# A change to a kernel

A Trainium2 kernel in Tile. Each change is traced through the code before it is run; then its result is given, and at the end why.

## The inputs

From the reference program:

~~~python
D_MODEL = 1024
BATCH = 1
SEQ = 256
DEPTH = 1
CHUNK = 64
RET_HEADS = 4
RET_HEAD_DIM = D_MODEL // 8
RET_WIDTH = RET_HEADS * RET_HEAD_DIM
POOL_WINDOWS = (2, 4, 8, 16)
POOL_GROUPS = len(POOL_WINDOWS)
POOL_GROUP_DIM = D_MODEL // 8
POOL_WIDTH = POOL_GROUPS * POOL_GROUP_DIM
MIX_WIDTH = RET_WIDTH + POOL_WIDTH
IN_WIDTH = 4 * RET_WIDTH + POOL_WIDTH
D_FF = ((8 * D_MODEL // 3 + 127) // 128) * 128
CONV_WIDTH = 3
ROPE_BASE = 10000.0
LN_EPS = 1e-5
RMS_EPS = 1e-6
DEEPNORM_ALPHA = (2.0 * DEPTH) ** 0.25
DEEPNORM_BETA = (8.0 * DEPTH) ** -0.25
Q_BLOCK = 128
HG_HEADS = 8
HG_DK = 128
HG_DV = D_MODEL // HG_HEADS
HG_KW = HG_HEADS * HG_DK
HG_VW = HG_HEADS * HG_DV
FOX_HEADS = 8
FOX_DH = 128
FOX_W = FOX_HEADS * FOX_DH
MEM_LEN = 256
MEM_HEADS = 4
MEM_DH = D_MODEL // MEM_HEADS
D_FF_2 = 2816
N_BRANCH = 2
EPS = 1e-6
IN_SPLITS = [HG_KW, HG_KW, HG_VW, HG_VW, FOX_W, FOX_W, FOX_W, FOX_HEADS, N_BRANCH * D_MODEL]
IN_COLS = sum(IN_SPLITS)
def setup_inputs(seed=0):
    out = dict(first_inputs(seed))
    for name, value in second_inputs(seed + 1).items():
        if name != "x":
            out[name + "_2"] = value
    return out
def setup_inputs(seed=0):
    import zlib
    import numpy as np
    out = dict(_drawn_inputs(seed))
    spreads = {}
    factors = {'conv_b': 8.0, 'b_gate_2': 8.0, 'ffn2_pre_g_2': 3.106, 'ffn2_post_g_2': 4.236}
    for name, (base, spread) in spreads.items():
        noise = np.random.default_rng([zlib.crc32(name.encode()), seed]).standard_normal(out[name].shape)
        drawn = base * np.exp(spread * noise) if base else spread * noise
        out[name] = __import__('jax').numpy.asarray(drawn.astype(out[name].dtype))
    for name, factor in factors.items():
        out[name] = (out[name] * factor).astype(out[name].dtype)
    return out
~~~

## The kernel

This version passes the check below. Parts that the changes do not touch are left out, as marked.

~~~python
from contextlib import ExitStack
import concourse.bass as bass
import concourse.tile as tile
from concourse import mybir
from concourse._compat import with_exitstack
F32 = mybir.dt.float32
F32R = mybir.dt.float32r
U8 = mybir.dt.uint8
AF = mybir.ActivationFunctionType
ALU = mybir.AluOpType
MULT, ADD, SUB, MIN, MAX = ALU.mult, ALU.add, ALU.subtract, ALU.min, ALU.max
D = 1024
T = 256
KD = 8
NFF = 22
LN_EPS = 1e-5
RMS_EPS = 1e-6
ALPHA = 2.0 ** 0.25
RING = 8
RAW = 11
SLOTS = 52
COLS = [
    ("pool_scale", 4), ("ln1_g", 8), ("ln1_b", 8), ("conv_w0", 22), ("conv_w1", 22), ("conv_w2", 22),
    ("conv_b", 22), ("ln2_g", 8), ("ln2_b", 8), ("f1_pre", 8), ("f1_post", 8), ("mix_pre", 8),
    ("lb0", 8), ("lb1", 8), ("hg_g", 8), ("b_gate", 16), ("mix_post", 8), ("mem_pre", 8),
    ("mem_kv", 8), ("mem_post", 8), ("f2_pre", 8), ("f2_post", 8), ("fox_b", 1),
]
ROWS = ["ln1_g", "ln1_b", "ln2_g", "ln2_b", "f1_post", "mix_post", "mem_post", "f2_post"]
COL = {}
_n = 0
for _name, _w in COLS:
    COL[_name] = _n
    _n += _w
NCOL = _n
TAB = [("fmask", 256), ("ident", 128), ("sel", 8)]
TAB1 = [("ropeC", 256), ("ropeS", 256), ("dt", 1024), ("win", 1536)]
TOFF = {}
_n = 0
for _name, _w in TAB:
    TOFF[_name] = (_n, _w)
    _n += _w
NTAB = _n
for _name, _w in TAB1:
    TOFF[_name] = (_n, _w)
    _n += _w
NTAB1 = _n
LEVELS = (0, 1, 2, 4, 8, 16)
MOFF = [0, 128, 192, 256, 320, 384, 448]
FILL1, FILL2, FILL3, FILL4 = ["k"] * 4, ["k"] * 4, ["v"] * 2, ["v"] * 2
FILLS1, FILLS2, FILLS3, FILLS4 = (12, 4, 4, 4), (12, 4, 4, 4), (18, 4, 4, 4), (18, 4, 4, 4)
def make_plan():
    plan = []
    cnt = {}
    def add(name, n=1):
        for _ in range(n):
            plan.append((name, cnt.setdefault(name, 0)))
            cnt[name] += 1
    def fill(kinds):
        for k in kinds:
            add("mk") if k == "k" else add("mv", 2)
    add("p", 4)
    add("v", 4)
    for _ in range(4):
        add("q"), add("k")
    add("g", 4)
    add("wo1", 8)
    fill(FILL1)
    for _ in range(NFF):
        add("gate0"), add("val0")
    add("down0", NFF)
    fill(FILL2)
    for _ in range(NFF):
        add("gate1"), add("up1")
    add("down1", NFF)
    fill(FILL3)
    add("ia", 8)
    for _ in range(8):
        add("fa"), add("qa")
    for g in range(2):
        add("vb", 4)
        for _ in range(4):
            add("kb"), add("qb")
    add("gt", 8)
    add("brb", 8)
    add("gt", 8)
    add("ga", 8)
    add("bra", 8)
    add("wo2", 8)
    fill(FILL4)
    add("mq", 8)
    add("mo", 8)
    for _ in range(NFF):
        add("gate2"), add("up2")
    add("down2", NFF)
    return plan
PLAN = make_plan()
NP = len(PLAN)
class Stream:
    def __init__(self, nc, w, raw_p, ring_p):
        self.nc, self.w, self.raw_p, self.ring_p = nc, w, raw_p, ring_p
        self.raw = {}
        self.parts = {}
        self.n_dma = self.n_hi = self.n_split = self.n_take = self.n_done = 0
    def _dma(self):
        t = self.raw_p.tile([128, 1024], F32, tag="w", name="raw")
        self.nc.sync.dma_start(out=t, in_=self.w[self.n_dma])
        self.raw[self.n_dma] = t
        self.n_dma += 1
    def _hi(self):
        if self.n_hi == self.n_dma:
            self.prefetch()
        hi = self.ring_p.tile([128, 1024], F32R, tag="hi", name="whi")
        self.nc.scalar.copy(out=hi, in_=self.raw[self.n_hi])
        self.parts[self.n_hi] = hi
        self.n_hi += 1
    def _lo(self):
        i = self.n_split
        if self.n_hi <= i:
            self._hi()
        lo = self.raw_p.tile([128, 1024], F32R, tag="w", name="wlo")
        self.nc.vector.tensor_sub(out=lo, in0=self.raw.pop(i), in1=self.parts[i])
        self.parts[i] = (self.parts[i], lo)
        self.n_split += 1
        self.prefetch()
    def prefetch(self):
        while self.n_dma < min(NP, self.n_done + RAW - 1):
            self._dma()
    def take(self, name):
        i = self.n_take
        assert PLAN[i][0] == name, (i, PLAN[i], name)
        while self.n_split <= i:
            self._lo()
        self.n_take += 1
        return self.parts[i]
    def done(self, n=1):
        for _ in range(n):
            del self.parts[self.n_done]
            self.n_done += 1
    def pump(self, lag=1, most=None):
        if most is None:
            most = 1 if self.n_hi - self.n_take >= RING - 2 else 2
        while most and self.n_hi < min(NP, self.n_done - lag + RING):
            self._hi()
            most -= 1
        self.flush(1)
    def flush(self, keep=0):
        while self.n_split < self.n_hi - keep:
            self._lo()
@with_exitstack
def tile_model(ctx: ExitStack, tc: tile.TileContext, w, xT, xt, memT, memt, cols, rows, tabs, masks, wpool, wfb, out):
    nc = tc.nc
    PE, ACT, DVE = nc.tensor, nc.scalar, nc.vector
    const = ctx.enter_context(tc.tile_pool(name="const", bufs=1))
    raw_p = ctx.enter_context(tc.tile_pool(name="raw", bufs=RAW))
    ring_p = ctx.enter_context(tc.tile_pool(name="ring", bufs=RING))
    act_p = ctx.enter_context(tc.tile_pool(name="act", bufs=SLOTS))
    t1_p = ctx.enter_context(tc.tile_pool(name="t1", bufs=10))
    sm_p = ctx.enter_context(tc.tile_pool(name="sm", bufs=8))
    acc_p = ctx.enter_context(tc.tile_pool(name="acc", bufs=5, space=bass.MemoryType.PSUM))
    att_p = ctx.enter_context(tc.tile_pool(name="att", bufs=2, space=bass.MemoryType.PSUM))
    st_p = ctx.enter_context(tc.tile_pool(name="st", bufs=1, space=bass.MemoryType.PSUM))
    ctx.enter_context(tc.manual_schedule())
    def slot(name, dt=F32, shape=(128, 2, 256)):
        return act_p.tile(list(shape), dt, tag="u2", name=name)
    def t1(name="t1", dt=F32):
        return t1_p.tile([128, 256], dt, tag="t1", name=name)
    def small(name, n=2):
        return sm_p.tile([128, n], F32, tag="sm", name=name)
    def acc():
        return acc_p.tile([128, 512], F32, tag="acc", name="acc")
    def att():
        return att_p.tile([128, 512], F32, tag="att", name="att")
    class Act:
        def __init__(self, name, n, dt=F32, lazy=True):
            self.name, self.dt, self.t = name, dt, [None] * ((n + 1) // 2)
        def __getitem__(self, k):
            if self.t[k // 2] is None:
                self.t[k // 2] = slot(f"{self.name}{k // 2}", self.dt)
            return self.t[k // 2][:, k % 2, :]
        def pair(self, k):
            self[2 * k]
            return self.t[k]
    class HL:
        def __init__(self, name, n):
            self.h, self.l = Act(name + "h", n, F32R), Act(name + "l", n, F32R)
        def __getitem__(self, k):
            return self.h[k], self.l[k]
    c_sb = const.tile([128, NCOL], F32, name="c_sb")
    tab = const.tile([128, NTAB], F32, name="tab")
    mk_sb = const.tile([128, MOFF[-1]], U8, name="mk_sb")
# ... lines 191 to 194 left out
    wfb_sb = const.tile([128, 64], F32, name="wfb_sb")
    ones = const.tile([128, 1], F32, name="ones")
    eps = const.tile([128, 4], F32, name="eps")
    dummy = const.tile([128, 1], F32, name="dummy")
    sel = const.tile([40, 8], F32R, name="sel")
    onerow = const.tile([8, 256], F32, name="onerow")
    lb = const.tile([128, 2, 8], F32, name="lb")
    a_buf = [const.tile([128, 3, 2, 128], F32, name=f"a_buf{i}") for i in range(2)]
    def col(name, i):
        return c_sb[:, COL[name] + i:COL[name] + i + 1]
    def tb(name):
        a, n = TOFF[name]
        return tab[:, a:a + n]
    ident = tb("ident")
    EPS_LN, EPS_RMS, EPS_HALF = eps[:, 0:1], eps[:, 1:2], eps[:, 2:3]
    ws = Stream(nc, w, raw_p, ring_p)
    def mm3(out, wp, ws_, xp, start, stop):
        wh, wl = ws_(wp[0]), ws_(wp[1])
        PE.matmul(out=out, lhsT=wh, rhs=xp[0], start=start, stop=False)
        PE.matmul(out=out, lhsT=wh, rhs=xp[1], start=False, stop=False)
        PE.matmul(out=out, lhsT=wl, rhs=xp[0], start=False, stop=stop)
    def mm3i(out, xp, xs, wp, ws_, start, stop):
        xh, xl = xs(xp[0]), xs(xp[1])
        wh, wl = ws_(wp[0]), ws_(wp[1])
        PE.matmul(out=out, lhsT=xh, rhs=wh, start=start, stop=False)
        PE.matmul(out=out, lhsT=xh, rhs=wl, start=False, stop=False)
        PE.matmul(out=out, lhsT=xl, rhs=wh, start=False, stop=stop)
    def ksl(k):
        return lambda t: t[:, k * 128:(k + 1) * 128]
    def tok(a):
        return slice(a * 128, (a + 1) * 128)
    def project(name, hl, ps=None):
        wp = ws.take(name)
        ps = ps if ps is not None else acc()[:, 0:256]
        for k in range(KD):
            mm3(ps, wp, ksl(k), hl[k], k == 0, k == KD - 1)
        ws.done()
        return ps
    def project_i(name, hl, before_k=None, after=None):
        ps = [acc(), acc()]
        for p in range(4):
# ... lines 236 to 249 left out
        return ps
    def wave(names, hl, before_k=None, order=range(KD), K=KD):
        wps = [ws.take(n) for n in names]
        pss = [acc() for _ in names]
        order = list(order)
        for j, k in enumerate(order):
            if before_k:
                before_k(k)
            for wp, ps in zip(wps, pss):
                mm3(ps[:, 0:256], wp, ksl(k), hl[k], j == 0, j == K - 1)
        ws.done(len(names))
        return [ps[:, 0:256] for ps in pss]
    def project_t(name, hl, K, evac, late, order=None, before=None):
        n = K // 2
        for half in range(2):
            ps = [acc(), acc()]
            def part(p, wp, a):
                for kk in range(2):
                    k = 2 * (order[p] if order else p) + kk
                    mm3i(ps[a], hl[k], lambda t: t[:, tok(a)], wp, lambda t: t[:, kk * 512:(kk + 1) * 512],
                         p + kk == 0, 2 * p + kk == K - 1)
            m = n - late * half
            for p in range(m):
                if before and half == 0:
                    before(p)
                wp = ws.take(name)
                for a in range(2):
                    part(p, wp, a)
                ws.done()
                ws.pump()
            wps = [ws.take(name) for _ in range(m, n)]
            for a in range(2):
                for p, wp in enumerate(wps, m):
                    part(p, wp, a)
                evac(half, a, ps[a])
            ws.done(n - m)
    bg, bg2 = [], []
    def run_bg(q):
        if q:
            g = q.pop(0)
            try:
                next(g)
                q.insert(min(len(q), 1), g)
            except StopIteration:
                pass
    def tick(n=1):
        for q in (bg, bg2):
            for _ in range(n):
                run_bg(q)
    def step(n=1):
        ws.pump()
        tick(n)
    def drain_bg():
        while bg or bg2:
            tick()
    def tok_sum(st, c, parts):
        for a in range(2):
            for j, p in enumerate(parts):
                PE.matmul(out=st[:, c + a:c + a + 1], lhsT=p[:, tok(a)], rhs=ones, start=j == 0,
                          stop=j == len(parts) - 1)
    def bcast(out, v):
        for a in range(2):
            PE.matmul(out=out[:, tok(a)], lhsT=v[:, a:a + 1].to_broadcast([128, 128]), rhs=ident, start=True,
                      stop=True)
    def rstd_tok(st, c, scale, eps_ap, name, n=2):
        r = small(name, n)
        ACT.activation(out=r, in_=st[:, c:c + n], func=AF.Sqrt, scale=scale, bias=eps_ap)
        DVE.reciprocal(out=r, in_=r)
        return r
    class Presum:
        def __init__(self, n, name):
            self.s, self.first, self.pend, self.name = None, None, None, name
        def add(self, a):
            if self.first is None:
                self.first = a
                return
            if self.pend is not None:
                if self.s is None:
                    self.s = t1(self.name)
                    DVE.tensor_add(out=self.s, in0=self.first, in1=self.pend)
                else:
                    DVE.tensor_add(out=self.s, in0=self.s, in1=self.pend)
            self.pend = a
        def parts(self):
            return [self.s, self.pend]
    behind = []
    def catch_up():
        while behind:
            behind.pop(0)()
    def hilo(hl, k, src):
        ACT.copy(out=hl.h[k], in_=src)
        behind.append(lambda: DVE.tensor_sub(out=hl.l[k], in0=src, in1=hl.h[k]))
    def square_sum(src, to):
        junk = slot("sq", shape=(128, 512))
        ACT.activation(out=junk, in_=src, func=AF.Square, accum_out=to)
    def rstd2(ss, a, scale, eps_ap):
        r = small("rt", 1)
        DVE.tensor_add(out=r, in0=ss[:, 2 * a:2 * a + 1], in1=ss[:, 2 * a + 1:2 * a + 2])
        ACT.activation(out=r, in_=r, func=AF.Sqrt, scale=scale, bias=eps_ap)
        DVE.reciprocal(out=r, in_=r)
        return r
    def row_pair(name):
        t = [slot(f"{name}{h}", shape=(128, 512)) for h in range(2)]
        for h in range(2):
            i = ROWS.index(name)
            nc.gpsimd.dma_start(out=t[h], in_=rows[i, h * 512:(h + 1) * 512].partition_broadcast(128))
        return t
    def turn(src, j):
        ps = att()
        for kk in range(2):
            for a in range(2):
                PE.transpose(ps[:, kk * 256 + a * 128:kk * 256 + (a + 1) * 128],
                             src[a, j // 2][:, tok((2 * j + kk) % 4)], ident)
        return [ps[:, 0:256], ps[:, 256:512]]
    def turns(src, make, fills):
        for j in range(4):
            fill(fills[j])
            for kk, v in enumerate(turn(src, j)):
                make(2 * j + kk, v)
        fill_rest()
        fill_late()
        ws.pump(1, 4)
        ws.flush()
    memhl = HL("mem", 8)
    mem_k = Act("mk", 8)
    mem_v = [[slot(f"mv{g}", shape=(128, 512)) for g in range(2)] for _ in range(0)]
    mem_vt = {}
    memR = {}
    filler = {"g": None}
    lazy = []
    nmk = [0]
    nmv = [0]
    def fill_gen(kinds):
        late = None
        for i, kind in enumerate(kinds):
            ps = acc() if i % 2 else att()
            if kind == "k":
                f = nmk[0]
                nmk[0] += 1
                wp = ws.take("mk")
                for k in range(KD):
                    mm3(ps[:, 0:256], wp, ksl(k), memhl[k], k == 0, k == KD - 1)
                    if k == 4 and late:
                        late()
                    if k < KD - 1:
                        yield
                ws.done()
                def late(ps=ps, f=f):
                    ACT.copy(out=mem_k[f], in_=ps[:, 0:256])
                    lazy.append(lambda: DVE.tensor_mul(out=mem_k[f], in0=mem_k[f], in1=memR["bc"]))
            else:
                c = nmv[0]
                nmv[0] += 1
                wps = [ws.take("mv"), ws.take("mv")]
                mem_vt[c] = slot(f"mv{c}")
                for a in range(2):
                    for k in range(KD):
                        mm3i(ps[:, a * 256:(a + 1) * 256], memhl[k], lambda t: t[:, tok(a)], wps[k // 4],
                             lambda t: t[:, (k % 4) * 256:(k % 4 + 1) * 256], k == 0, k == KD - 1)
                        if a == 0 and k == 4 and late:
                            late()
                        if a == 0 or k < KD - 1:
                            yield
                ws.done(2)
                def late(ps=ps, vt=mem_vt[c]):
                    for b in range(2):
                        ACT.mul(vt[:, b, :], ps[:, b * 256:(b + 1) * 256], memR["tok"][:, b:b + 1])
            yield
        filler["late"] = late
    def fill_late():
        f = filler.pop("late", None)
        if f:
            f()
    def fill_start(kinds):
        ws.pump(1, 8)
        ws.flush()
        filler["g"] = fill_gen(kinds)
    def fill(n):
        g = filler["g"]
        while g is not None and n:
            try:
                next(g)
            except StopIteration:
                filler["g"] = g = None
            n -= 1
    def fill_rest():
        fill(10 ** 6)
    x = Act("x", 8)
    for j in range(4):
        nc.scalar.dma_start(out=x.pair(j), in_=xT[:, j * 512:(j + 1) * 512])
    X = {}
    ws.prefetch()
    nc.gpsimd.dma_start(out=c_sb, in_=cols)
# ... lines 443 to 457 left out
    def preload(func):
        ACT.activation(out=dummy, in_=ones, func=func)
    warm = const.tile([128, 512], F32R, name="warm")
    DVE.memset(warm.bitcast(F32), 0.0)
    wps = att()
    for _ in range(14):
        PE.matmul(out=wps, lhsT=warm[:, 0:128], rhs=warm, start=True, stop=True)
    hl = HL("x0", 8)
    def x_parts(k):
        if k % 2 == 0:
            j = k // 2
            ACT.copy(out=hl.h.pair(j), in_=x.pair(j))
            DVE.tensor_sub(out=hl.l.pair(j), in0=x.pair(j), in1=hl.h.pair(j))
    def after_p():
        ws.pump()
# ... lines 473 to 487 left out
    def rope(ps, out):
        sw = slot("sw")
        for p0, p1 in ((0, 64), (64, 0)):
            ACT.copy(out=sw[p0:p0 + 64], in_=ps[p1:p1 + 64])
        cs, sn = (rope_sb[:, i:i + 1, :].to_broadcast([128, 2, 256]) for i in range(2))
        DVE.tensor_mul(out=out, in0=ps, in1=cs)
        DVE.tensor_mul(out=sw, in0=sw, in1=sn)
        DVE.tensor_add(out=out, in0=out, in1=sw)
    def retention(h, qk):
# ... lines 497 to 512 left out
        st = st_p.tile([128, 512], F32, tag="st", name="st")
# ... lines 514 to 516 left out
        st = st_p.tile([128, 512], F32, tag="st", name="st")
# ... lines 518 to 534 left out
    mem_ss = const.tile([128, 4], F32, name="mem_ss")
    def mem_prep():
        for k in range(8):
            g = col("mem_kv", k)
            ACT.mul(memhl.h[k], mem_in[k], g)
            if k % 2:
                j = k // 2
                ACT.activation(out=mem_tok[j], in_=mem_tok[j], func=AF.Square, accum_out=mem_ss[:, j:j + 1])
                yield
            DVE.scalar_tensor_tensor(out=memhl.l[k], in0=mem_in[k], scalar=g, in1=memhl.h[k], op0=MULT, op1=SUB)
    def mem_scale():
        r = const.tile([128, 2], F32, name="memRt")
        DVE.tensor_add(out=r, in0=mem_ss[:, 0:4:2], in1=mem_ss[:, 1:4:2])
        ACT.activation(out=r, in_=r, func=AF.Sqrt, scale=1.0 / D, bias=EPS_RMS)
        DVE.reciprocal(out=r, in_=r)
        memR["tok"] = r
    def mem_bcast():
        st = st_p.tile([128, 512], F32, tag="st", name="st")
        bcast(st[:, 0:256], memR["tok"])
        memR["bc"] = const.tile([128, 256], F32, name="memRb")
        ACT.copy(out=memR["bc"], in_=st[:, 0:256])
# ... lines 556 to 577 left out
        ps = acc()
# ... lines 579 to 597 left out
    class Ln:
        def __init__(self, name):
            self.z, self.st = {}, small("lnst", 4 * 6)
            self.rows = row_pair(name + "_g"), row_pair(name + "_b")
        def evac(self, h, a, ps):
            z = self.z[a, h] = slot("z", shape=(128, 512))
            DVE.scalar_tensor_tensor(out=z, in0=X[a, h], scalar=ALPHA, in1=ps, op0=MULT, op1=ADD)
            i = 2 * a + h
            DVE.bn_stats(out=self.st[:, 6 * i:6 * i + 6], in_=z)
            if h:
                mv, r = small("lnmv"), small("lnr")
                DVE.bn_aggr(out=mv, in_=self.st[:, 12 * a:12 * a + 12])
                ACT.activation(out=r[:, 0:1], in_=mv[:, 1:2], func=AF.Sqrt, scale=1.0, bias=EPS_LN)
                DVE.reciprocal(out=r[:, 0:1], in_=r[:, 0:1])
                DVE.scalar_tensor_tensor(out=r[:, 1:2], in0=mv[:, 0:1], scalar=-1.0, in1=r[:, 0:1], op0=MULT, op1=MULT)
                for hh in range(2):
                    z = self.z[a, hh]
                    DVE.tensor_scalar(out=z, in0=z, scalar1=r[:, 0:1], scalar2=r[:, 1:2], op0=MULT, op1=ADD)
        def to_x(self, a, h):
            DVE.tensor_mul(out=X[a, h], in0=self.z[a, h], in1=self.rows[0][h])
            DVE.tensor_add(out=X[a, h], in0=X[a, h], in1=self.rows[1][h])
    def affine_parts(hl, k, v, g, b):
        z = t1("hz")
        ACT.activation(out=z, in_=v, func=AF.Identity, scale=g, bias=b)
        ACT.copy(out=hl.h[k], in_=z)
        DVE.tensor_sub(out=hl.l[k], in0=z, in1=hl.h[k])
    preload(AF.Sqrt)
    ln = Ln("ln1")
    project_t("wo1", mixin, KD, ln.evac, 2, order=[2, 3, 0, 1])
    fill_start(FILL1)
    mem_scale()
    preload(AF.Silu)
    hl = HL("h", 8)
    turns(ln.z, lambda k, v: affine_parts(hl, k, v, col("ln1_g", k), col("ln1_b", k)), FILLS1)
    for a in range(2):
        for h in range(2):
            lazy.append(lambda a=a, h=h, ln=ln: ln.to_x(a, h))
    hid = HL("hid0", NFF)
    def conv_gate(f, pg):
        h = t1("ch")
        ACT.activation(out=h, in_=pg, func=AF.Identity, scale=col("conv_w2", f), bias=col("conv_b", f))
        catch_up()
        DVE.scalar_tensor_tensor(out=h[:, 1:256], in0=pg[:, 0:255], scalar=col("conv_w1", f), in1=h[:, 1:256],
                                 op0=MULT, op1=ADD)
        DVE.scalar_tensor_tensor(out=h[:, 2:256], in0=pg[:, 0:254], scalar=col("conv_w0", f), in1=h[:, 2:256],
                                 op0=MULT, op1=ADD)
        ACT.activation(out=h, in_=h, func=AF.Silu)
        return h
    def conv_val(f, h, pv):
        DVE.tensor_mul(out=h, in0=h, in1=pv)
        hilo(hid, f, h)
        ws.pump()
        if f == 4:
            mem_bcast()
        if f > 4 and lazy:
            lazy.pop(0)()
    pss = wave(["gate0", "val0"] * 2, hl)
    for f in range(2):
# ... lines 656 to 675 left out
    ln = Ln("ln2")
    gb = const.tile([128, 2, 8], F32, name="gb")
# ... lines 678 to 682 left out
        def __init__(self, name, scale=1.0):
            self.rows, self.f, self.scale = row_pair(name), {}, scale
            self.ss, self.sx = small("pss", 4), small("psx", 4)
        def evac(self, h, a, ps):
            f = self.f[a, h] = slot("f", shape=(128, 512))
            square_sum(ps, self.ss[:, 2 * a + h:2 * a + h + 1])
            DVE.tensor_mul(out=f, in0=ps, in1=self.rows[h])
            if h:
                r = rstd2(self.ss, a, self.scale / D, EPS_RMS if self.scale == 1.0 else EPS_HALF)
                for hh in range(2):
                    DVE.scalar_tensor_tensor(out=X[a, hh], in0=self.f[a, hh], scalar=r, in1=X[a, hh], op0=MULT, op1=ADD)
                    self.after(hh, a)
        def after(self, h, a):
            square_sum(X[a, h], self.sx[:, 2 * a + h:2 * a + h + 1])
    class PostN(Post):
        def __init__(self, name, scale=1.0):
            super().__init__(name, scale)
            self.xn = {}
        def after(self, h, a):
            super().after(h, a)
            if h:
                r = rstd2(self.sx, a, 1.0 / D, EPS_RMS)
                for hh in range(2):
                    z = self.xn[a, hh] = slot("xn", shape=(128, 512))
                    DVE.tensor_scalar_mul(out=z, in0=X[a, hh], scalar1=r)
    def scaled_parts(hl, k, v, g):
        ACT.mul(hl.h[k], v, g)
        DVE.scalar_tensor_tensor(out=hl.l[k], in0=v, scalar=g, in1=hl.h[k], op0=MULT, op1=SUB)
    def rms_row(sx):
        r = small("rr2")
        DVE.tensor_add(out=r, in0=sx[:, 0:4:2], in1=sx[:, 1:4:2])
        ACT.activation(out=r, in_=r, func=AF.Sqrt, scale=1.0 / D, bias=EPS_RMS)
        DVE.reciprocal(out=r, in_=r)
        st = st_p.tile([128, 512], F32, tag="st", name="st")
        bcast(st[:, 0:256], r)
        return st[:, 0:256]
    def to_sbuf(row):
        b = t1_p.tile([128, 256], F32, tag="rbc", name="rbc", bufs=2)
        ACT.copy(out=b, in_=row)
        return b
    def swiglu(names, hl, sums):
        hid = HL("hid", NFF)
        gate, up = names
        pss = wave([gate, up] * 2, hl)
        row = rms_row(sums())
        preload(AF.Silu)
        row = to_sbuf(row)
        def gate_evac(pg):
            catch_up()
            g = t1("sw_g")
            DVE.tensor_mul(out=g, in0=pg, in1=row)
            ACT.activation(out=g, in_=g, func=AF.Silu)
            return g
        def up_evac(f, g, pu):
            u = t1("sw_u")
            DVE.tensor_mul(out=u, in0=pu, in1=row)
            DVE.tensor_mul(out=u, in0=u, in1=g)
            hilo(hid, f, u)
            ws.pump()
            if f > 4 and lazy:
                lazy.pop(0)()
        pg = project(gate, hl)
        for f in range(2):
            g = gate_evac(pss[2 * f])
            ws.pump(1, 1)
            up_evac(f, g, pss[2 * f + 1])
        g = gate_evac(pg)
        ws.pump()
        up_evac(2, g, project(up, hl))
        for f in range(3, NFF):
            g = gate_evac(project(gate, hl))
            ws.pump()
            up_evac(f, g, project(up, hl))
        catch_up()
        return hid
    fill_start(FILL2)
    hl = HL("h", 8)
    turns(ln.z, lambda k, v: affine_parts(hl, k, v, gb[:, 0, k:k + 1], gb[:, 1, k:k + 1]), FILLS2)
    def sums():
        sx = small("sx", 4)
        for a in range(2):
            for h in range(2):
                ln.to_x(a, h)
                square_sum(X[a, h], sx[:, 2 * a + h:2 * a + h + 1])
        return sx
    hid = swiglu(("gate1", "up1"), hl, sums)
    preload(AF.Sqrt)
    post = PostN("f1_post", 4.0)
    project_t("down1", hid, NFF, post.evac, 3)
    fill_start(FILL3)
    hl = HL("h", 8)
    turns(post.xn, lambda k, v: scaled_parts(hl, k, v, col("mix_pre", k)), FILLS3)
    preload(AF.Sigmoid)
    oa = Act("oa", 8)
    oa_rms = Presum(8, "poa")
    i_sb = {}
    hg_done = []
    def hgrn(hp, qa, ka, fa):
        A = a_buf[hp % 2]
        tt = slot("tt", shape=(128, 512))
        Tm, off = fa.rearrange("p h t -> p (h t)"), 0
        iv = i_sb[hp // 2]
        def odd(v, m):
            return v.rearrange("p n (j two c) -> p n j two c", two=2, c=m)[:, :, :, 1, :]
        def level_mm(m):
            n = 64 if m else 128
            s = att()[:, 0:4 * n].rearrange("p (g c) -> p g c", c=n)
            for t in range(2):
                for h in range(2):
                    q = qa[:, h:h + 1, tok(t)]
                    PE.matmul(out=s[:, 2 * t + h, :], lhsT=ka[:, h, tok(t)], rhs=odd(q, m)[:, 0] if m else q[:, 0],
                              start=True, stop=True)
            return s
        Ad = A[:, 0:2].rearrange("p t h c -> p (t h) c")
        def merge(s, m):
            li = LEVELS.index(m)
            mk = mk_sb[:, MOFF[li]:MOFF[li + 1]].unsqueeze(1).to_broadcast([128, 4, MOFF[li + 1] - MOFF[li]])
            if m == 0:
                DVE.copy_predicated(Ad, mk, s)
            else:
                DVE.copy_predicated(odd(Ad, m), mk.rearrange("p n (j c) -> p n j c", c=m),
                                    s.rearrange("p n (j c) -> p n j c", c=m))
# ... lines 805 to 856 left out
    def mix_step(rate=0.8):
        ws.pump()
        credit["h"] += rate
        if credit["h"] >= 1.0:
            credit["h"] -= 1.0
            run_bg(bg)
        run_bg(bg2)
    wfb_h = const.tile([128, 64], F32R, name="wfb_h")
    wfb_l = const.tile([128, 64], F32R, name="wfb_l")
# ... lines 866 to 868 left out
        qa, ka, fa = slot("qa"), slot("ka"), slot("fa")
# ... lines 870 to 884 left out
    chl = const.tile([40, 256], F32R, name="chl")
# ... lines 886 to 905 left out
        vb = vb_sb[h // 4]
# ... lines 907 to 962 left out
        ps = project("gt", hl)
# ... lines 964 to 979 left out
        ps = project("gt", hl)
# ... lines 981 to 986 left out
    def u_make(h):
        catch_up()
        DVE.scalar_tensor_tensor(out=sgs[h], in0=oa[h], scalar=col("hg_g", h), in1=sgs[h], op0=MULT, op1=MULT)
        hilo(u, h, sgs[h])
# ... lines 991 to 993 left out
    for h in range(8):
        ps = project("ga", hl)
        if h == 0:
            st = st_p.tile([128, 512], F32, tag="st", name="st")
# ... lines 998 to 1010 left out
    for f in (6, 7):
        DVE.tensor_mul(out=gates[f], in0=gates[f], in1=row)
    y = HL("y", 8)
    def y_evac(f, pa):
        DVE.tensor_mul(out=gates[f], in0=pa, in1=gates[f])
        DVE.tensor_add(out=gates[f], in0=gates[f], in1=yb[f])
        catch_up()
        hilo(y, f, gates[f])
    ws.flush()
    pss = wave(["bra"] * 2, u)
    for f in range(2):
        y_evac(f, pss[f])
        ws.pump()
    for f in range(2, 8):
        y_evac(f, project("bra", u))
        ws.pump()
    catch_up()
    preload(AF.Sqrt)
    post = PostN("mix_post")
    project_t("wo2", y, KD, post.evac, 2)
    fill_start(FILL4)
    hl = HL("h", 8)
    turns(post.xn, lambda k, v: scaled_parts(hl, k, v, col("mem_pre", k)), FILLS4)
    preload(AF.Exp)
    mq = Act("mq", 8)
    mo_in = HL("moi", 8)
    att_done = []
    def mem_att(h):
        sc = att()
        for a in range(2):
            for e in range(2):
                PE.matmul(out=sc[:, a * 256:(a + 1) * 256], lhsT=mq[2 * h + e][:, tok(a)], rhs=mem_k[2 * h + e],
                          start=e == 0, stop=e == 1)
        p = slot("mp")
        mn, sm = small("mmn"), small("msm")
        DVE.tensor_reduce(out=mn, in_=sc.rearrange("p (a s) -> p a s", a=2), axis=mybir.AxisListType.X, op=MIN)
        for a in range(2):
            ACT.activation(out=p[:, a, :], in_=sc[:, a * 256:(a + 1) * 256], func=AF.Exp, scale=-1.0,
                           bias=mn[:, a:a + 1], accum_out=sm[:, a:a + 1])
        DVE.reciprocal(out=sm, in_=sm)
        for a in range(2):
            DVE.tensor_scalar_mul(out=p[:, a, :], in0=p[:, a, :], scalar1=sm[:, a:a + 1])
        yield
        pt = att()
        for s in range(2):
            for a in range(2):
                PE.transpose(pt[:, s * 256 + a * 128:s * 256 + (a + 1) * 128], p[:, a, s * 128:(s + 1) * 128], ident)
        pT = slot("mpT")
        ACT.copy(out=pT, in_=pt.rearrange("p (s t) -> p s t", s=2))
        yield
        o = att()
        for e in range(2):
            for s in range(2):
                PE.matmul(out=o[:, e * 256:(e + 1) * 256], lhsT=mem_vt[h][:, s, e * 128:(e + 1) * 128],
                          rhs=pT[:, s, :], start=s == 0, stop=s == 1)
        ov = o.rearrange("p (e t) -> p e t", e=2)
        ACT.copy(out=mo_in.h.pair(h), in_=ov)
        DVE.tensor_sub(out=mo_in.l.pair(h), in0=ov, in1=mo_in.h.pair(h))
        att_done.append(h)
    pss = wave(["mq"] * 2, hl)
    for f in range(8):
        ps = pss[f] if f < 2 else project("mq", hl)
        ACT.mul(mq[f], ps, -1.0 / 16.0)
        if f % 2:
            bg.append(mem_att(f // 2))
        ws.pump()
        if f > 1:
            tick(2)
    def mo_k(p):
        if p:
            tick(2)
        while p not in att_done:
            tick()
        if p == 3:
            preload(AF.Sqrt)
    post = Post("mem_post")
    project_t("mo", mo_in, KD, post.evac, 2, before=mo_k)
    hl = HL("h", 8)
    turns(X, lambda k, v: scaled_parts(hl, k, v, col("f2_pre", k)), [0] * 4)
    g_tok = row_pair("f2_post")
    hid = swiglu(("gate2", "up2"), hl, lambda: post.sx)
    preload(AF.Sqrt)
    ss = small("ss", 4)
    fg = {}
    def out_evac(h, a, ps):
        fg[a, h] = slot("fg", shape=(128, 512))
        square_sum(ps, ss[:, 2 * a + h:2 * a + h + 1])
        DVE.tensor_mul(out=fg[a, h], in0=ps, in1=g_tok[h])
        if h:
            r = rstd2(ss, a, 4.0 / D, EPS_HALF)
            for hh in range(2):
                DVE.scalar_tensor_tensor(out=X[a, hh], in0=fg[a, hh], scalar=r, in1=X[a, hh], op0=MULT, op1=ADD)
                (nc.sync, nc.scalar)[hh].dma_start(out=out[tok(a), hh * 512:(hh + 1) * 512], in_=X[a, hh])
    project_t("down2", hid, NFF, out_evac, 4)
def _tables():
    import numpy as np
    tabs = np.zeros((128, NTAB1), np.float32)
    def put(name, v):
        a, n = TOFF[name]
        tabs[:v.shape[0], a:a + n] = v
    dh = 128
    inv_freq = np.float32(10000.0) ** (-np.arange(0, dh, 2, dtype=np.float32) / np.float32(dh))
    ang = np.arange(T, dtype=np.float32)[:, None] * inv_freq.astype(np.float32)[None, :]
    cos, sin = np.cos(ang).T, np.sin(ang).T
    put("ropeC", np.concatenate([cos, cos], 0))
    put("ropeS", np.concatenate([-sin, sin], 0))
    j = np.arange(128)[:, None]
    i = np.arange(256)[None, :]
    dts = []
    for h in range(4):
        lg = np.log(1.0 - 2.0 ** (-5.0 - h))
        same = (j // 64) == (i // 64)
        wgt = np.where(same, np.exp(lg * np.abs(i - j)), np.where(i // 64 > j // 64, np.exp(lg * (i - j)), 0.0))
        dts.append(wgt * dh ** -0.5)
    put("dt", np.concatenate(dts, 1).astype(np.float32))
    fm = np.zeros((128, 256), np.float32)
    fm[:, 128:] = np.where(np.arange(128)[None, :] > np.arange(128)[:, None], 1e30, 0.0)
    put("fmask", fm)
    put("ident", np.eye(128, dtype=np.float32))
    win = np.zeros((128, 4, 3, 128))
    src = np.arange(T)[:, None]
    dst = np.arange(T)[None, :]
    for g, wdw in enumerate((2, 4, 8, 16)):
        m = ((src <= dst) & (src > dst - wdw)) / np.minimum(dst + 1.0, wdw) - (src == dst)
        win[:, g, 0], win[:, g, 1], win[:, g, 2] = m[:128, :128], m[:128, 128:], m[128:, 128:]
    put("win", win.reshape(128, -1).astype(np.float32))
    sel = np.zeros((40, 8), np.float32)
    for h in range(8):
        sel[h, h] = sel[32 + h, h] = 1.0
    put("sel", sel)
    s = np.arange(128)[:, None]
    t = np.arange(128)[None, :]
    masks = [s == t]
    for m in LEVELS[1:]:
        v = ((s // (2 * m)) == (t // (2 * m))) & (s // m % 2 == 0)
        masks.append(v.reshape(128, -1, 2, m)[:, :, 1].reshape(128, 64))
    return tabs, np.concatenate(masks, 1).astype(np.float32)
def _pieces(inputs):
    import numpy as np
    def ii(a):
        K, F = a.shape
        v = a.reshape(K // 128, 128, F // 128, 128).transpose(2, 0, 1, 3).reshape(-1, 8, 128, 128)
        return v.transpose(0, 2, 1, 3).reshape(-1, 128, 1024)
    def tokens(a, n):
        K, F = a.shape
        per = 1024 // n
        v = a.reshape(K // 128 // per, per, 128, F // n, n).transpose(3, 0, 2, 1, 4)
        return v.reshape(-1, 128, 1024)
    a = {k: np.asarray(v) for k, v in inputs.items()}
    w1 = a["w_in"][0]
    p = {"q": ii(w1[:, 0:512]), "k": ii(w1[:, 512:1024]), "v": tokens(w1[:, 1024:1536], 512),
         "g": ii(w1[:, 1536:2048]), "p": tokens(w1[:, 2048:2560], 512)}
    p["wo1"] = tokens(a["w_out"][0], 512).reshape(2, 4, 128, 1024)[:, [2, 3, 0, 1]].reshape(8, 128, 1024)
    ff = NFF * 128
    p["val0"], p["gate0"] = ii(a["w_up"][0][:, :ff]), ii(a["w_up"][0][:, ff:])
    p["down0"] = tokens(a["w_down"][0], 512)
    for n, s in ((1, "ffn1"), (2, "ffn2")):
        wi = a[f"{s}_w_in_2"][0]
        p[f"gate{n}"], p[f"up{n}"] = ii(wi[:, :ff]), ii(wi[:, ff:])
        p[f"down{n}"] = tokens(a[f"{s}_w_down_2"][0], 512)
    w2 = a["w_in_2"][0]
    c = 1024
    p["qa"], p["fa"], p["ia"], p["ga"] = ii(w2[:, 0:c]), ii(w2[:, c:2 * c]), tokens(w2[:, 2 * c:3 * c], 512), ii(w2[:, 3 * c:4 * c])
    p["qb"], p["kb"], p["vb"] = ii(w2[:, 4 * c:5 * c]), ii(w2[:, 5 * c:6 * c]), tokens(w2[:, 6 * c:7 * c], 512)
    p["gt"] = ii(w2[:, 7 * c + 8:])
    p["bra"], p["brb"], p["wo2"] = ii(a["w_branch_a_2"][0]), ii(a["w_branch_b_2"][0]), tokens(a["w_out_2"][0], 512)
    p["mq"], p["mo"] = ii(a["w_mq_2"][0]), tokens(a["w_mo_2"][0], 512)
    wkv = a["w_mkv_2"][0]
    p["mk"], p["mv"] = ii(wkv[:, :c]), tokens(wkv[:, c:], 256)
    out = np.empty((NP, 128, 1024), np.float32)
    for i, (name, n) in enumerate(PLAN):
        out[i] = p[name][n]
    wfb = w2[:, 7 * c:7 * c + 8].reshape(8, 128, 8).transpose(1, 0, 2).reshape(128, 64)
    return out, wfb
def kernel(**inputs):
    import numpy as np
    import concourse.bacc as _bacc
    import concourse.tile as _tile
    from concourse.bass_utils import run_bass_kernel_spmd as _run
    a = {k: np.asarray(v) for k, v in inputs.items()}
    w, wfb = _pieces(inputs)
    tabs, masks = _tables()
    def feat(t):
        return t.reshape(T, 8, 128).transpose(2, 1, 0).reshape(128, 2048)
    src = {
        "pool_scale": a["pool_scale"][0], "ln1_g": a["ln1_g"][0], "ln1_b": a["ln1_b"][0],
        "conv_w0": a["conv_w"][0, 0], "conv_w1": a["conv_w"][0, 1], "conv_w2": a["conv_w"][0, 2],
        "conv_b": a["conv_b"][0], "ln2_g": a["ln2_g"][0], "ln2_b": a["ln2_b"][0],
        "f1_pre": a["ffn1_pre_g_2"][0], "f1_post": a["ffn1_post_g_2"][0], "mix_pre": a["mix_pre_g_2"][0],
        "lb0": a["hg_lb_logits_2"][0].reshape(-1), "lb1": a["hg_lb_logits_2"][1].reshape(-1),
        "hg_g": a["hg_norm_g_2"][0], "b_gate": a["b_gate_2"][0], "mix_post": a["mix_post_g_2"][0],
        "mem_pre": a["mem_pre_g_2"][0], "mem_kv": a["mem_kv_g_2"][0], "mem_post": a["mem_post_g_2"][0],
        "f2_pre": a["ffn2_pre_g_2"][0], "f2_post": a["ffn2_post_g_2"][0],
    }
    cols = np.zeros((128, NCOL), np.float32)
    for name, n in COLS:
        if name == "fox_b":
            cols[0:8, COL[name]] = a["fox_f_bias_2"][0]
        else:
            cols[:, COL[name]:COL[name] + n] = src[name].reshape(n, 128).T
    def tokens(t):
        return t.reshape(2, 128, 2, 512).transpose(1, 0, 2, 3).reshape(128, 2048)
    arrays = {
        "in_w_dram": w, "in_x_dram": feat(a["x"][0]), "in_xt_dram": tokens(a["x"][0]),
        "in_mem_dram": feat(a["mem_2"][0]), "in_memt_dram": tokens(a["mem_2"][0]),
        "in_cols_dram": cols, "in_rows_dram": np.stack([src[n] for n in ROWS]),
        "in_tabs_dram": tabs, "in_masks_dram": masks,
        "in_wpool_dram": a["w_pool"][0].transpose(1, 0, 2).reshape(128, 512), "in_wfb_dram": wfb,
    }
    arrays = {k: np.ascontiguousarray(v) for k, v in arrays.items()}
    nc = _bacc.Bacc("TRN2", target_bir_lowering=False, num_devices=1)
    args = [nc.dram_tensor(k, v.shape, mybir.dt.from_np(v.dtype), kind="ExternalInput").ap() for k, v in arrays.items()]
    args.append(nc.dram_tensor("out_0_dram", (T, D), F32, kind="ExternalOutput").ap())
    with _tile.TileContext(nc) as tc:
        tile_model(tc, *args)
    r = _run(nc, [arrays], core_ids=[0])
    o = r.results[0]["out_0_dram"]
    return np.ascontiguousarray(o.reshape(1, T, D))
~~~

## The check

Each version is built for the chip and then run in the instruction-level simulator with its race detector on. The run must end, and the outputs must be finite and agree with the reference within bounds. A version can fail by a data race, a semaphore race, a deadlock, NaN or inf, wrong values, a read of memory that it has not written, or a refusal by the build. The simulator fills memory that was never written with NaN and refuses most reads of bytes that still belong to an earlier tile. Tile gives a tile its slot at its first write; tiles of one tag take their slots in the order in which the code first writes them, while other ready work may be reordered; a deadlock over slots is found when the kernel is built.

## Change 1, to the kernel above

~~~diff
--- before.py
+++ after.py
@@ -46,61 +46,19 @@
 NTAB1 = _n
 LEVELS = (0, 1, 2, 4, 8, 16)
 MOFF = [0, 128, 192, 256, 320, 384, 448]
-FILL1, FILL2, FILL3, FILL4 = ["k"] * 4, ["k"] * 4, ["v"] * 2, ["v"] * 2
-FILLS1, FILLS2, FILLS3, FILLS4 = (12, 4, 4, 4), (12, 4, 4, 4), (18, 4, 4, 4), (18, 4, 4, 4)
-def make_plan():
-    plan = []
-    cnt = {}
-    def add(name, n=1):
-        for _ in range(n):
-            plan.append((name, cnt.setdefault(name, 0)))
-            cnt[name] += 1
-    def fill(kinds):
-        for k in kinds:
-            add("mk") if k == "k" else add("mv", 2)
-    add("p", 4)
-    add("v", 4)
-    for _ in range(4):
-        add("q"), add("k")
-    add("g", 4)
-    add("wo1", 8)
-    fill(FILL1)
-    for _ in range(NFF):
-        add("gate0"), add("val0")
-    add("down0", NFF)
-    fill(FILL2)
-    for _ in range(NFF):
-        add("gate1"), add("up1")
-    add("down1", NFF)
-    fill(FILL3)
-    add("ia", 8)
-    for _ in range(8):
-        add("fa"), add("qa")
-    for g in range(2):
-        add("vb", 4)
-        for _ in range(4):
-            add("kb"), add("qb")
-    add("gt", 8)
-    add("brb", 8)
-    add("gt", 8)
-    add("ga", 8)
-    add("bra", 8)
-    add("wo2", 8)
-    fill(FILL4)
-    add("mq", 8)
-    add("mo", 8)
-    for _ in range(NFF):
-        add("gate2"), add("up2")
-    add("down2", NFF)
-    return plan
-PLAN = make_plan()
-NP = len(PLAN)
+FILLS = {"ln1": (3, 5, 5, 5, 0), "ln2": (3, 5, 5, 5, 0), "mix": (12, 4, 4, 4, 0), "mq": (12, 4, 4, 4, 0)}
+PIECES = {"p": 4, "v": 4, "q": 4, "k": 4, "g": 4, "wo1": 8, "mk": 8, "mv": 8, "ia": 8, "fa": 8, "qa": 8, "vb": 8,
+          "kb": 8, "qb": 8, "gt": 16, "brb": 8, "ga": 8, "bra": 8, "wo2": 8, "mq": 8, "mo": 8}
+for _i, _name in enumerate(("val", "up", "up")):
+    PIECES.update({f"gate{_i}": NFF, f"{_name}{_i}": NFF, f"down{_i}": NFF})
+NP = sum(PIECES.values())
 class Stream:
     def __init__(self, nc, w, raw_p, ring_p):
         self.nc, self.w, self.raw_p, self.ring_p = nc, w, raw_p, ring_p
         self.raw = {}
         self.parts = {}
         self.n_dma = self.n_hi = self.n_split = self.n_take = self.n_done = 0
+        self.order, self.count = [], {}
     def _dma(self):
         t = self.raw_p.tile([128, 1024], F32, tag="w", name="raw")
         self.nc.sync.dma_start(out=t, in_=self.w[self.n_dma])
@@ -127,15 +85,14 @@
             self._dma()
     def take(self, name):
         i = self.n_take
-        assert PLAN[i][0] == name, (i, PLAN[i], name)
         while self.n_split <= i:
             self._lo()
         self.n_take += 1
-        return self.parts[i]
+        n = self.count[name] = self.count.get(name, 0) + 1
+        self.order.append((name, n - 1))
+        return self.parts.pop(i)
     def done(self, n=1):
-        for _ in range(n):
-            del self.parts[self.n_done]
-            self.n_done += 1
+        self.n_done += n
     def pump(self, lag=1, most=None):
         if most is None:
             most = 1 if self.n_hi - self.n_take >= RING - 2 else 2
@@ -278,6 +235,7 @@
                 ws.done()
                 ws.pump()
             wps = [ws.take(name) for _ in range(m, n)]
+            ws.flush()
             for a in range(2):
                 for p, wp in enumerate(wps, m):
                     part(p, wp, a)
@@ -366,7 +324,7 @@
             fill(fills[j])
             for kk, v in enumerate(turn(src, j)):
                 make(2 * j + kk, v)
-        fill_rest()
+        fill(fills[4])
         fill_late()
         ws.pump(1, 4)
         ws.flush()
@@ -379,18 +337,17 @@
     lazy = []
     nmk = [0]
     nmv = [0]
-    def fill_gen(kinds):
-        late = None
-        for i, kind in enumerate(kinds):
-            ps = acc() if i % 2 else att()
-            if kind == "k":
+    def fill_gen():
+        for i in range(12):
+            ps = acc()
+            if i < 8:
                 f = nmk[0]
                 nmk[0] += 1
                 wp = ws.take("mk")
                 for k in range(KD):
                     mm3(ps[:, 0:256], wp, ksl(k), memhl[k], k == 0, k == KD - 1)
-                    if k == 4 and late:
-                        late()
+                    if k == 4:
+                        fill_late()
                     if k < KD - 1:
                         yield
                 ws.done()
@@ -401,29 +358,29 @@
                 c = nmv[0]
                 nmv[0] += 1
                 wps = [ws.take("mv"), ws.take("mv")]
-                mem_vt[c] = slot(f"mv{c}")
                 for a in range(2):
                     for k in range(KD):
                         mm3i(ps[:, a * 256:(a + 1) * 256], memhl[k], lambda t: t[:, tok(a)], wps[k // 4],
                              lambda t: t[:, (k % 4) * 256:(k % 4 + 1) * 256], k == 0, k == KD - 1)
-                        if a == 0 and k == 4 and late:
-                            late()
+                        if a == 0 and k == 4:
+                            fill_late()
                         if a == 0 or k < KD - 1:
                             yield
                 ws.done(2)
-                def late(ps=ps, vt=mem_vt[c]):
+                def late(ps=ps, c=c):
+                    vt = mem_vt[c] = slot(f"mv{c}")
                     for b in range(2):
                         ACT.mul(vt[:, b, :], ps[:, b * 256:(b + 1) * 256], memR["tok"][:, b:b + 1])
+            filler["late"] = late
             yield
-        filler["late"] = late
+        yield
+        yield
+        fill_late()
     def fill_late():
-        f = filler.pop("late", None)
-        if f:
-            f()
-    def fill_start(kinds):
-        ws.pump(1, 8)
-        ws.flush()
-        filler["g"] = fill_gen(kinds)
+        late = filler.pop("late", None)
+        if late:
+            late()
+    filler["g"] = fill_gen()
     def fill(n):
         g = filler["g"]
         while g is not None and n:
@@ -432,8 +389,6 @@
             except StopIteration:
                 filler["g"] = g = None
             n -= 1
-    def fill_rest():
-        fill(10 ** 6)
     x = Act("x", 8)
     for j in range(4):
         nc.scalar.dma_start(out=x.pair(j), in_=xT[:, j * 512:(j + 1) * 512])
@@ -622,13 +577,12 @@
         ACT.copy(out=hl.h[k], in_=z)
         DVE.tensor_sub(out=hl.l[k], in0=z, in1=hl.h[k])
     preload(AF.Sqrt)
+    mem_scale()
     ln = Ln("ln1")
     project_t("wo1", mixin, KD, ln.evac, 2, order=[2, 3, 0, 1])
-    fill_start(FILL1)
-    mem_scale()
+    hl = HL("h", 8)
+    turns(ln.z, lambda k, v: affine_parts(hl, k, v, col("ln1_g", k), col("ln1_b", k)), FILLS["ln1"])
     preload(AF.Silu)
-    hl = HL("h", 8)
-    turns(ln.z, lambda k, v: affine_parts(hl, k, v, col("ln1_g", k), col("ln1_b", k)), FILLS1)
     for a in range(2):
         for h in range(2):
             lazy.append(lambda a=a, h=h, ln=ln: ln.to_x(a, h))
@@ -755,9 +709,8 @@
             up_evac(f, g, project(up, hl))
         catch_up()
         return hid
-    fill_start(FILL2)
     hl = HL("h", 8)
-    turns(ln.z, lambda k, v: affine_parts(hl, k, v, gb[:, 0, k:k + 1], gb[:, 1, k:k + 1]), FILLS2)
+    turns(ln.z, lambda k, v: affine_parts(hl, k, v, gb[:, 0, k:k + 1], gb[:, 1, k:k + 1]), FILLS["ln2"])
     def sums():
         sx = small("sx", 4)
         for a in range(2):
@@ -769,9 +722,8 @@
     preload(AF.Sqrt)
     post = PostN("f1_post", 4.0)
     project_t("down1", hid, NFF, post.evac, 3)
-    fill_start(FILL3)
     hl = HL("h", 8)
-    turns(post.xn, lambda k, v: scaled_parts(hl, k, v, col("mix_pre", k)), FILLS3)
+    turns(post.xn, lambda k, v: scaled_parts(hl, k, v, col("mix_pre", k)), FILLS["mix"])
     preload(AF.Sigmoid)
     oa = Act("oa", 8)
     oa_rms = Presum(8, "poa")
@@ -1028,14 +980,17 @@
     preload(AF.Sqrt)
     post = PostN("mix_post")
     project_t("wo2", y, KD, post.evac, 2)
-    fill_start(FILL4)
     hl = HL("h", 8)
-    turns(post.xn, lambda k, v: scaled_parts(hl, k, v, col("mem_pre", k)), FILLS4)
+    turns(post.xn, lambda k, v: scaled_parts(hl, k, v, col("mem_pre", k)), FILLS["mq"])
     preload(AF.Exp)
     mq = Act("mq", 8)
     mo_in = HL("moi", 8)
     att_done = []
     def mem_att(h):
+        while nmv[0] == 0 and filler["g"]:
+            fill(1)
+        while lazy:
+            lazy.pop(0)()
         sc = att()
         for a in range(2):
             for e in range(2):
@@ -1058,6 +1013,8 @@
         pT = slot("mpT")
         ACT.copy(out=pT, in_=pt.rearrange("p (s t) -> p s t", s=2))
         yield
+        while h not in mem_vt:
+            fill(1)
         o = att()
         for e in range(2):
             for s in range(2):
@@ -1086,7 +1043,7 @@
     post = Post("mem_post")
     project_t("mo", mo_in, KD, post.evac, 2, before=mo_k)
     hl = HL("h", 8)
-    turns(X, lambda k, v: scaled_parts(hl, k, v, col("f2_pre", k)), [0] * 4)
+    turns(X, lambda k, v: scaled_parts(hl, k, v, col("f2_pre", k)), [0] * 5)
     g_tok = row_pair("f2_post")
     hid = swiglu(("gate2", "up2"), hl, lambda: post.sx)
     preload(AF.Sqrt)
@@ -1102,6 +1059,8 @@
                 DVE.scalar_tensor_tensor(out=X[a, hh], in0=fg[a, hh], scalar=r, in1=X[a, hh], op0=MULT, op1=ADD)
                 (nc.sync, nc.scalar)[hh].dma_start(out=out[tok(a), hh * 512:(hh + 1) * 512], in_=X[a, hh])
     project_t("down2", hid, NFF, out_evac, 4)
+    assert ws.count == PIECES
+    return ws.order
 def _tables():
     import numpy as np
     tabs = np.zeros((128, NTAB1), np.float32)
@@ -1145,7 +1104,7 @@
         v = ((s // (2 * m)) == (t // (2 * m))) & (s // m % 2 == 0)
         masks.append(v.reshape(128, -1, 2, m)[:, :, 1].reshape(128, 64))
     return tabs, np.concatenate(masks, 1).astype(np.float32)
-def _pieces(inputs):
+def _pieces(inputs, order):
     import numpy as np
     def ii(a):
         K, F = a.shape
@@ -1178,17 +1137,15 @@
     wkv = a["w_mkv_2"][0]
     p["mk"], p["mv"] = ii(wkv[:, :c]), tokens(wkv[:, c:], 256)
     out = np.empty((NP, 128, 1024), np.float32)
-    for i, (name, n) in enumerate(PLAN):
+    for i, (name, n) in enumerate(order):
         out[i] = p[name][n]
-    wfb = w2[:, 7 * c:7 * c + 8].reshape(8, 128, 8).transpose(1, 0, 2).reshape(128, 64)
-    return out, wfb
+    return out
 def kernel(**inputs):
     import numpy as np
     import concourse.bacc as _bacc
     import concourse.tile as _tile
     from concourse.bass_utils import run_bass_kernel_spmd as _run
     a = {k: np.asarray(v) for k, v in inputs.items()}
-    w, wfb = _pieces(inputs)
     tabs, masks = _tables()
     def feat(t):
         return t.reshape(T, 8, 128).transpose(2, 1, 0).reshape(128, 2048)
@@ -1211,18 +1168,20 @@
     def tokens(t):
         return t.reshape(2, 128, 2, 512).transpose(1, 0, 2, 3).reshape(128, 2048)
     arrays = {
-        "in_w_dram": w, "in_x_dram": feat(a["x"][0]), "in_xt_dram": tokens(a["x"][0]),
+        "in_x_dram": feat(a["x"][0]), "in_xt_dram": tokens(a["x"][0]),
         "in_mem_dram": feat(a["mem_2"][0]), "in_memt_dram": tokens(a["mem_2"][0]),
         "in_cols_dram": cols, "in_rows_dram": np.stack([src[n] for n in ROWS]),
         "in_tabs_dram": tabs, "in_masks_dram": masks,
-        "in_wpool_dram": a["w_pool"][0].transpose(1, 0, 2).reshape(128, 512), "in_wfb_dram": wfb,
+        "in_wpool_dram": a["w_pool"][0].transpose(1, 0, 2).reshape(128, 512), "in_wfb_dram": a["w_in_2"][0][:, 7 * D:7 * D + 8].reshape(8, 128, 8).transpose(1, 0, 2).reshape(128, 64),
     }
     arrays = {k: np.ascontiguousarray(v) for k, v in arrays.items()}
     nc = _bacc.Bacc("TRN2", target_bir_lowering=False, num_devices=1)
-    args = [nc.dram_tensor(k, v.shape, mybir.dt.from_np(v.dtype), kind="ExternalInput").ap() for k, v in arrays.items()]
+    args = [nc.dram_tensor("in_w_dram", (NP, 128, 1024), F32, kind="ExternalInput").ap()]
+    args += [nc.dram_tensor(k, v.shape, mybir.dt.from_np(v.dtype), kind="ExternalInput").ap() for k, v in arrays.items()]
     args.append(nc.dram_tensor("out_0_dram", (T, D), F32, kind="ExternalOutput").ap())
     with _tile.TileContext(nc) as tc:
-        tile_model(tc, *args)
+        order = tile_model(tc, *args)
+    arrays["in_w_dram"] = _pieces(inputs, order)
     r = _run(nc, [arrays], core_ids=[0])
     o = r.results[0]["out_0_dram"]
     return np.ascontiguousarray(o.reshape(1, T, D))
~~~

### Trace

1. Hunks in order.
 - Plan: `PLAN` goes; `PIECES` and five-entry `FILLS` come in.
 - `Stream`: `take` logs (name, count) and pops `parts`; `done` only adds. Touches tags `hi` (8) and `w` (11).
 - `project_t`: a `ws.flush()` after the tail takes.
 - `turns`: `fill(fills[4])` replaces `fill_rest()`.
 - `fill_gen`: one generator of 12 units, always on `acc()` (5 banks); `late` kept in `filler`; the `mv` slot is allocated in `late`.
 - `mem_scale()` moves ahead of `Ln("ln1")`, `preload(AF.Silu)` after the turns.
 - `mem_att`: fills on demand and drains `lazy`.
 - Host: weights packed after the trace, `in_w_dram` declared by shape, `wfb` inline.

2. Do the counts match? `PIECES` gives gate0/val0/down0, gate1/up1/down1, gate2/up2/down2 at 22 each. The old plan has gt 8+8=16, mk 4+4=8 and mv 2·2+2·2=8. All names agree, and dict equality ignores order. The generator takes 8 mk and 4·2 mv if it is run to its end (step 8).

3. Does each take read its own weights? DMA i reads `w[i]`, take i returns part i, and `order[i]` names it; `_pieces` fills `out[i]` from that list before `_run`. The second occurrence of a name gets n=1, as before. Argument order stays w, x, xt, mem, memt, cols, rows, tabs, masks, wpool, wfb. Columns 7·1024 to +8 equal the old `7 * c:7 * c + 8`. Closed by `arrays["in_w_dram"] = _pieces(inputs, order)`.

4. Generator trips. An mk unit costs 8 nexts (seven yields in the loop, one after `done`); an mv unit costs 16.
 - ln1: 3+5+5+5+0=18, so two units and k=0,1 of the third.
 - ln2: total 36, so four units and k=0..3 of the fifth.
 - mix: 24 more, total 60: seven units and four steps.
 - mq: total 84: eight mk units (64), mv0 (80), four steps of mv1.
 So one unit is suspended after each of these turns, holding its weight pair (two for an mv unit) and one acc bank.

5. Does a held weight deadlock the ring? Piece i stays live while far more than 8 later pieces pass. A strict rotation would block at i+8. The tag `u2` answers this: `mem_k` lives from ln1 to `mem_att` while well over 52 other `u2` tiles come and go, so slots come from a free pool. Then only the live number counts. `done` is not called for the held piece, so `n_hi - n_done` is exactly that number, bounded to 7 by `self.n_hi < min(NP, self.n_done - lag + RING)`. Direct takes add little: wave 4 + held 1 = 5; the down2 tail is 4, with the filler finished; the mo tail is 2 plus at most 2 mv.

6. Tag `w`: unsplit raws plus live los is `n_dma - n_done` ≤ 10, and one lo being written makes 11 = `RAW`. The new flush splits only pieces whose hi is already issued, each lo freeing its raw. Popping `parts` at take is safe, because `_lo` touches only `i = self.n_split`, never a taken index. Closed by `RAW - 1` in `prefetch`.

7. PSUM banks. Five acc slots.
 - gate0: wave 4 + held 1 = 5. The evacuation that follows is partly left out.
 - gate1: the wave holds 4, the suspended fifth mk unit holds 1, and `pg = project(gate, hl)` is written before `gate_evac(pss[0])`: six against five in text order. Is that a cycle? The sixth tile waits for the release of `pss[0]`, whose last access is a DVE multiply. That needs `row`, copied by ACT from `st`, whose PE broadcast `row = rms_row(sums())` precedes `pg`. Nothing in the chain needs `pg`, and `catch_up` there has no PE work queued from this block. So the PE stalls until DVE reads `pss[0]`; ready work on the other engines may go ahead of the blocked first write. It closes as a stall unless `manual_schedule` forces one total order.
 - mix phase: a held bank leaves four; fox, hgrn and project_i are partly left out, so nothing is claimed about them.
 - mem_att: a fill unit and its unevacuated predecessor make 2, and the wave or `mo` pair makes 2; a `project` on top makes at most 5.

8. Does the filler end, and are its results there in time? `mem_att(0)`: `nmv[0]` is already 2, so its first loop does nothing. mk7 finishes at step 64 and its `late` runs at step 69 (k==4 of mv0), so all eight `mem_k` are written and the scalings of mk4 to mk7 sit in `lazy`; `while lazy` drains them before `sc`. `mem_vt[0]` comes from `fill_late()` at the end of the mq turns. `mem_vt[1]` appears at step 101, `mem_vt[2]` at 117. For h=3 the last unit ends at 128; two more yields follow, then the closing `fill_late()` writes it at step 131. No endless loop; the generator is never re-entered, since it calls only `fill_late`.

9. Is `memR` ready? The token factor is now made before wo1. `project_t` between the old and new places has no tick, so `mem_ss` has the same earlier writers; the `mem_prep` calls are left out but precede both places. `memR["bc"]` is set at f==4 of conv0 and lazies pop only at f>4; the two early mk lazies and four `to_x` fit in 17 pops.

10. Do suspended accumulations keep their sums? PSUM bits belong to the 2 KiB bank and quadrant, as the Trainium skill's PSUM page states. Each acc tile is `[128, 512]` F32, one full bank, so other groups' `start=True` clears other banks. Within an mv unit the a=1 columns start after the a=0 group has ended.

11. `u2` slots. Memory results now come no earlier than before, so the FFN phases hold the same or fewer. In `mem_att`: X 4, memhl 8, mem_k 4, mem_v 4, hl 8, mq 4, moi 8, four temporaries and two rows: 46 of 52. Closed by `SLOTS = 52`.

12. Weighing. Values, order, counts and lifetimes close. The riskiest access is the sixth acc tile, gate1's `pg` beside the suspended mk unit. It is closed by `DVE.tensor_mul(out=g, in0=pg, in1=row)` on `pss[0]`, which depends on no later PE work. The remaining doubt is a slot deadlock there or in the left-out mix phase. The forecast is a pass, with deadlock as the main alternative.

Verdict before the run: it passes the check (chance of passing: 64 in 100).

### Result

The version passed the check.

## Why change 1 passed

A near version deadlocked:

~~~text
DeadlockException: Deadlock detected!
Tile acc_1288 (needed by I-1298, InstMatmult from kernel.py::170) is waiting for a slot of tag 'acc' (without tag= or offset=, a tile's tag is its name) of pool 'acc' (bufs=5); all of that tag's slots are held by acc_1196, acc_1238, acc_1285, acc_1286, acc_1287.
If the tiles on a line above must be live at the same time, raise bufs= for their tag or give some of them another tag.
  line 1177, in kernel: with _tile.TileContext(nc) as tc:
~~~

From that version to this one:

~~~diff
--- before.py
+++ after.py
@@ -326,4 +326,5 @@
                 make(2 * j + kk, v)
         fill(fills[4])
+        fill_late()
         ws.pump(1, 4)
         ws.flush()
@@ -338,5 +339,4 @@
     nmv = [0]
     def fill_gen():
-        late = None
         for i in range(12):
             ps = acc()
@@ -347,6 +347,6 @@
                 for k in range(KD):
                     mm3(ps[:, 0:256], wp, ksl(k), memhl[k], k == 0, k == KD - 1)
-                    if k == 4 and late:
-                        late()
+                    if k == 4:
+                        fill_late()
                     if k < KD - 1:
                         yield
@@ -363,6 +363,6 @@
                         mm3i(ps[:, a * 256:(a + 1) * 256], memhl[k], lambda t: t[:, tok(a)], wps[k // 4],
                              lambda t: t[:, (k % 4) * 256:(k % 4 + 1) * 256], k == 0, k == KD - 1)
-                        if a == 0 and k == 4 and late:
-                            late()
+                        if a == 0 and k == 4:
+                            fill_late()
                         if a == 0 or k < KD - 1:
                             yield
@@ -372,8 +372,13 @@
                     for b in range(2):
                         ACT.mul(vt[:, b, :], ps[:, b * 256:(b + 1) * 256], memR["tok"][:, b:b + 1])
+            filler["late"] = late
             yield
         yield
         yield
-        late()
+        fill_late()
+    def fill_late():
+        late = filler.pop("late", None)
+        if late:
+            late()
     filler["g"] = fill_gen()
     def fill(n):
~~~

The place where it could most easily break is the set of five `acc` banks at `wave(["gate0", "val0"] * 2, hl)`. The ln1 fills make 3+5+5+5+0 = 18 steps: two mk units finish and the third stops after k=1. That third unit holds one bank. The second unit's bank must already be copied out, because the wave takes four: 1+4 = 5. The line that ensures this is `fill_late()` after `fill(fills[4])` in `turns`, fed by `filler["late"] = late`.

The near version kept `late` local and called it only at k==4 of the following unit, or once after the last unit; for the second unit, 18 steps reach neither. Two filler banks stayed held. The message fits: five holders, `acc_1196` and `acc_1238` likely the two units, `acc_1285` to `acc_1287` likely three wave tiles, and `acc_1288` the fourth. The message does not name the phase; gate0 comes first, and ln2 would leave the same pair. The missing evacuation is traced only in the ln2 turns, likely behind ACT and DVE work that needs the blocked wave.

The rule, from the message and the code: a pending evacuation must be issued before later code claims the last slots, if it would otherwise stand on its engine behind work that needs the blocked tile. The kernel before the change finished every fill unit with `fill_rest()` and then called `fill_late()`. The deadlock was found at the build, so nothing reaches a chip.

The trace in hindsight. The forecast was right. Step 7 decided it: its gate0 count of 4 + 1 = 5 is correct, but no line there explains why the finished predecessor holds no bank. Step 8 cites the `fill_late()` at the end of `turns` only for `mem_vt[0]`, and step 12 ranks the sixth tile at gate1 above this place. The step counts 18, 36, 60, 84 and 131 recount correctly, as do the 17 pops and the 46 slots.

The pass settles for the builder the doubt over `pg` under `manual_schedule`, and the left-out mix phase. Step 7 guessed about the scheduler; steps 7 and 9 touched left-out lines.

To carry over. When a filler that used to run to its end is left suspended across later phases, count at each suspension point both its open PSUM tile and the finished tile whose evacuation is still pending. Find the line that issues that evacuation before the next wave claims the remaining banks.
